# A change to a kernel

A Trainium2 kernel in raw Bass. Each change is traced through the code before it is run; then its result is given, and at the end why.

## The inputs

From the reference program:

~~~python
D_MODEL = 2048
BATCH = 1
SEQ = 256
DEPTH = 1
MEM_LEN = 256
HEAD_DIM = 64
A_WIDTH = 3 * D_MODEL // 8
A_HEADS = A_WIDTH // HEAD_DIM
A_PATTERNS = ((128, 1), (512, 4), (2048, 16))
B_WIDTH = D_MODEL // 4
B_HEADS = B_WIDTH // HEAD_DIM
BLOCK_Q = 128
C_HEADS = 4
C_VW = 3 * D_MODEL // 8
C_DV = C_VW // C_HEADS
C_DK = C_DV // 2
C_KW = C_HEADS * C_DK
C_GATE_RANK = 16
C_GATE_TAU = 16.0
C_CHUNK = 64
MIX_WIDTH = A_WIDTH + B_WIDTH + C_VW
PROJ_SPLITS = (A_WIDTH, A_WIDTH, A_WIDTH, B_WIDTH, B_WIDTH, B_WIDTH, B_HEADS, C_KW, C_KW, C_VW, C_VW, C_GATE_RANK)
PROJ_WIDTH = sum(PROJ_SPLITS)
CROSS_HEADS = 4
CROSS_DH = 128
CROSS_WIDTH = CROSS_HEADS * CROSS_DH
D_FF = ((8 * D_MODEL // 3 + 127) // 128) * 128
CONV_W = 3
REL_BUCKETS = 32
REL_MAX_DIST = 2048
EPS = 1e-6
NSA_HEADS = 8
NSA_KV_GROUPS = 2
NSA_HPG = NSA_HEADS // NSA_KV_GROUPS
NSA_HEAD_DIM = 128
NSA_WIDTH = NSA_HEADS * NSA_HEAD_DIM
NSA_KV_WIDTH = NSA_KV_GROUPS * NSA_HEAD_DIM
CMP_BLOCK = 32
def setup_inputs(seed=0):
    out = dict(first_inputs(seed))
    for name, value in second_inputs(seed + 1).items():
        if name != "x":
            out[name + "_2"] = value
    return out
def setup_inputs(seed=0):
    import zlib
    import numpy as np
    out = dict(_drawn_inputs(seed))
    spreads = {}
    factors = {'mem_norm': 6.445,
     'f_bias': 46.784,
     'c_gate_b': 3.023,
     'norm_cross': 8.0,
     'conv_b': 5.035,
     'ln1_w_2': 4.812,
     'cmp_pe_k_2': 116.183,
     'cmp_pe_v_2': 97.764,
     'gdn_norm_w_2': 22.223,
     'ln2_w_2': 13.176,
     'ln_f_w_2': 21.877,
     'norm_ffn': 3.702,
     'rel_table_2': 10.739,
     'cmp_w1_k_2': 2.686}
    for name, (base, spread) in spreads.items():
        noise = np.random.default_rng([zlib.crc32(name.encode()), seed]).standard_normal(out[name].shape)
        drawn = base * np.exp(spread * noise) if base else spread * noise
        out[name] = jnp.asarray(drawn.astype(out[name].dtype))
    for name, factor in factors.items():
        out[name] = (out[name] * factor).astype(out[name].dtype)
    return out
~~~

## The kernel

This version passes the check below. Parts that the changes do not touch are left out, as marked.

~~~python
import numpy as np
from contextlib import ExitStack
import concourse.bass as bass
from concourse import mybir
F32 = mybir.dt.float32
F32R = mybir.dt.float32r
ACT = mybir.ActivationFunctionType
ALU = mybir.AluOpType
AX = mybir.AxisListType
P = 128
S = 256
TT = S // P
D = 2048
KD = D // P
# ... lines 15 to 17 left out
CH = 512
# ... lines 19 to 21 left out
A_W, A_H, A_D = 768, 12, 64
B_W, B_H = 512, 8
# ... lines 24 to 31 left out
N_H, N_G, N_D = 8, 2, 128
N_CMP, CB, CSTR, CHID = 15, 32, 16, 256
G_H, G_D = 8, 128
FF2 = 8192
P2_KC, P2_VC, P2_Q, P2_KS, P2_KW, P2_VS, P2_VW = 0, 256, 512, 1536, 1792, 2048, 2304
P2_N = 2560
REL = 32
TOE = 384
# ... lines 40 to 44 left out
    four = [4] * 4
# ... lines 46 to 56 left out
def build(nc, t_in, out):
    ctx = ExitStack()
    with ctx:
        def sb(name, shape, dt=F32, c=ctx):
            return c.enter_context(nc.sbuf_tensor(name, shape, dt))
        def sem(name):
            return ctx.enter_context(nc.semaphore(name))
        pe_, act_, dve_ = nc.tensor, nc.scalar, nc.vector
# ... lines 65 to 71 left out
        ident = sb("ident", [P, P])
        tri = sb("tri", [P, TT, S])
        gains = sb("gains", [P, 6, KD])
# ... lines 75 to 78 left out
        wk = [ctx.enter_context(nc.psum_tensor(f"wk{i}", [P, 512], F32)) for i in range(6)]
# ... lines 80 to 82 left out
        toe2 = nc.dram_tensor("toe2_scratch", (P, N_H * TOE), F32, kind="Internal").ap()
# ... lines 84 to 88 left out
        evac = [sem("evac0"), sem("evac1")]
        at_end = {k: sem(f"{k}_stage") for k in ("pe", "act", "dve")}
        landed = {}
        stages = []
# ... lines 93 to 136 left out
            def load(self, e):
                def body(n, first):
                    for j in range(self.ipc):
                        i = self.b + n * self.ipc + j
                        if not (first and self.b + j < RAW):
                            e.wait_ge(lo_ready, (i - RAW + 1) * 2)
                        elif self.b == 0:
                            x_load(e, j)
                        e.dma_start(w_raw[:, (self.slot(n, j)) % RAW, 0:self.cols(j)],
                                    self.w[bass.ds(n * self.ipc + j, 1), :, 0:self.cols(j)].rearrange(
                                        "a p f -> p (a f)")).then_inc(raw_ready[self.slot(n, j) % RAW], 16)
                self.chunks(e, body)
# ... lines 149 to 262 left out
            def pe(self, e):
                def body(n, first):
                    for j in range(self.ipc):
                        self.pe_item(e, n, j, first)
                        if first and ("pe", j) in self.behind:
                            self.behind["pe", j](e)
                        if self.epi and j == 0 and not first:
                            self.epi.pe(e, n - 1)
                    if first and "pe" in self.after_first:
                        self.after_first["pe"](e)
                self.chunks(e, body)
                if self.epi and not self.epi_later:
                    self.epi.pe(e, self.n - 1)
# ... lines 276 to 285 left out
        def rows_to(dst, width=CH, f=ACT.Copy, norm=None):
            def ea(e, n):
                if norm:
                    e.wait_ge(scaled, norm.ready)
                act_.activation(dst[:, 0, bass.ds(n * width, width)], acc[0][:, 0:width], f,
                                scale=norm.inv(0) if norm else 1.0).then_inc(evac[0], 1)
            def ed(e, n, t):
                o = dst[:, t, bass.ds(n * width, width)]
                if norm:
                    dve_.tensor_scalar(o, acc[t][:, 0:width], norm.inv(t), None, ALU.mult).then_inc(evac[t], 1)
                else:
                    dve_.tensor_copy(o, acc[t][:, 0:width]).then_inc(evac[t], 1)
            return ea, ed
# ... lines 299 to 323 left out
        fenced = {k: sem(f"{k}_fence") for k in ("pe", "act", "dve")}
        fences = [0]
        class Together:
# ... lines 327 to 346 left out
            def pieces(self, k, e):
                walks = {}
                for q, i, p in self.order[k]:
                    w = self.work[i]
                    if p == 0:
                        for other in fenced:
                            if other != k and self.after.get(i):
                                e.wait_ge(fenced[other], max(self.through[other][d] for d in self.after[i]))
                        walks[i] = w.walk(k, e)
                    next(walks[i])
                    if p == w.parts - 1:
                        for _ in walks[i]:
                            pass
                        e.drain().then_inc(fenced[k], 1)
# ... lines 361 to 395 left out
        def to_lhs(src, n, hi, lo, kt0=0, gain=None):
# ... lines 397 to 399 left out
            def pe(e):
                for p in range(n // 2):
                    if p >= W:
                        e.wait_ge(turned_lo, base + p - W + 1)
                    for i in (2 * p, 2 * p + 1):
                        for t in range(TT):
                            c = (i % 2) * S + t * P
                            mm = pe_.matmul(wk[p % W][:, c:c + P], src(t, i), ident[:], start=True, stop=True,
                                            is_transpose=True)
                    mm.then_inc(turned, 1)
            def act(e):
                for p in range(n // 2):
# ... lines 412 to 416 left out
                    else:
                        for i in (2 * p, 2 * p + 1):
                            ins = act_.activation(hi[:, kt0 + i, :], b[:, (i % 2) * S:(i % 2 + 1) * S], ACT.Copy,
                                                  scale=gain[:, i:i + 1])
# ... lines 421 to 436 left out
        def turn(name, src, n, hi, lo, kt0=0):
            s = Steps(name, *to_lhs(src, n, hi, lo, kt0))
            s.unmet = True
            s.lhs_from = (turns[0] - n // 2, kt0)
            return s
        tr_done = sem("tr_done")
        tr_out = sem("tr_out")
        tr_groups = [0]
        def to_tiles(pairs, scale=None, banks=None, per=4, ready=None):
            base = tr_groups[0]
            tr_groups[0] += len(pairs)
            banks = banks or (wk[0], wk[1], wk[2], wk[3])
            B = len(banks)
            def pe(e):
                for i, (src, dst) in enumerate(pairs):
                    if ready and i % per == 0:
                        ready(e, i // per)
                    if i >= B:
                        e.wait_ge(tr_out, base + i - B + 1)
                    for t in range(TT):
                        a = src(t)
                        mm = pe_.matmul(banks[i % B][0:a.shape[1], t * P:(t + 1) * P], a, ident[:],
                                        start=True, stop=True, is_transpose=True)
                    mm.then_inc(tr_done, 1)
                    if i % per == per - 1 or i == len(pairs) - 1:
                        yield
            def act(e):
                for i, (src, dst) in enumerate(pairs):
                    e.wait_ge(tr_done, base + i + 1)
                    bank = banks[i % B][0:dst.shape[0], 0:S]
                    if len(dst.shape) == 3:
                        bank = bank.rearrange("p (t c) -> p t c", t=TT)
                    act_.activation(dst, bank, ACT.Copy,
                                    scale=1.0 if scale is None else scale[i]).then_inc(tr_out, 1)
                    if i % per == per - 1 or i == len(pairs) - 1:
                        yield
            parts = -(-len(pairs) // per)
            if parts == 1:
                return (lambda e: list(pe(e))), (lambda e: list(act(e))), None, 1
            return pe, act, None, parts
# ... lines 477 to 500 left out
        class Along:
            def __init__(self, gemm, gain, junk, row=None, turns_=True, hi=h_hi, lo=h_lo, banks=(4, 5), block=None,
                         ready=None):
# ... lines 504 to 520 left out
            def out(self, e, c):
                for t in range(TT):
                    e.wait_ge(evac[t], self.gemm.c + c + 1)
# ... lines 524 to 543 left out
            def turn(self, e, c, pairs=None):
# ... lines 545 to 549 left out
                for p in pairs or (2 * c, 2 * c + 1):
                    if p >= B:
                        e.wait_ge(turned_lo, self.base + p - B + 1)
# ... lines 553 to 611 left out
        def norm_to_lhs(name, src, rows, hi, lo, gain, need=None):
# ... lines 613 to 616 left out
            def pe(e):
                if need:
                    need(e)
                tp(e)
# ... lines 621 to 635 left out
        s_max = sem("s_max")
# ... lines 637 to 656 left out
        def attention(name, units, L, PT, need=None, needs={}, pe_needs={}, v_need=None, scores_first=False):
# ... lines 658 to 805 left out
        def load(e, name, dst, src, after=None):
            if name not in landed:
                landed[name] = sem("in_" + name)
            if after is not None:
                for k in at_end:
                    e.wait_ge(at_end[k], after)
            e.dma_start(dst, src).then_inc(landed[name], 16)
        def got(e, name, loads=1):
            if name not in landed:
                landed[name] = sem("in_" + name)
            e.wait_ge(landed[name], 16 * loads)
        pool_steps = []
        def at(label):
            return [s.name for s in stages].index(label)
        def in_blocks(name, src, n, kt0, lhs_of, ready, each=1, banks=None):
# ... lines 821 to 825 left out
            def pe(e):
                for b in range(blocks):
                    ready(e, b)
                    for p in range(b * each, (b + 1) * each):
                        if p >= B:
                            e.wait_ge(turned_lo, base + p - B + 1)
                        for i in (2 * p, 2 * p + 1):
                            for t in range(TT):
                                c = (i % 2) * S + t * P
                                mm = pe_.matmul(banks[p % B][:, c:c + P], src(t, i), ident[:], start=True, stop=True,
                                                is_transpose=True)
                        mm.then_inc(turned, 1)
                    yield
                yield
# ... lines 840 to 928 left out
        def toe_pe(e):
            got(e, "toe_tables", 6)
            e.wait_ge(turned_lo, Mix.base + 4)
            for i in range(2):
                pe_.matmul(wk[2 + i][0:(A_H, N_H)[i], 0:TOE], trel[i], tw[i], start=True, stop=True).then_inc(toe_mm, 1)
        def toe_dve(e):
            got(e, "toe_tables", 6)
            for i in range(2):
                e.wait_ge(toe_mm, i + 1)
                dve_.tensor_tensor(tsum[i], wk[2 + i][0:(A_H, N_H)[i], 0:TOE], tadd[i], ALU.add).then_inc(toe_out, 1)
# ... lines 939 to 948 left out
            def f(e):
                got(e, f"x{c}")
                for p in (2 * c, 2 * c + 1):
                    if p >= len(wk):
                        e.wait_ge(turned_lo, Mix.base + p - len(wk) + 1)
                    for i in (2 * p, 2 * p + 1):
                        for t in range(TT):
                            o = (i % 2) * S + t * P
                            mm = pe_.matmul(wk[p % len(wk)][:, o:o + P], x[:, t, i * P:(i + 1) * P], ident[:],
                                            start=True, stop=True, is_transpose=True)
                    mm.then_inc(turned, 1)
            return f
        def mix_hi(c):
            def f(e):
                for p in (2 * c, 2 * c + 1):
                    e.wait_ge(turned, Mix.base + p + 1)
                    for i in (2 * p, 2 * p + 1):
                        ins = act_.activation(h_hi[:, i, :], wk[p % len(wk)][:, (i % 2) * S:(i % 2 + 1) * S], ACT.Copy,
                                              scale=gains[:, 0, i:i + 1])
                    ins.then_inc(turned_hi, 1)
            return f
        def mix_lo(c):
            def f(e):
                for p in (2 * c, 2 * c + 1):
                    e.wait_ge(turned_hi, Mix.base + p + 1)
                    for i in (2 * p, 2 * p + 1):
                        ins = dve_.scalar_tensor_tensor(
                            out=h_lo[:, i, :], in0=wk[p % len(wk)][:, (i % 2) * S:(i % 2 + 1) * S],
                            scalar=gains[:, 0, i:i + 1], in1=h_hi[:, i, :].bitcast(F32), op0=ALU.mult,
                            op1=ALU.subtract)
# ... lines 979 to 996 stand in the diff
        stages.append(Steps("start", start_pe, start_act, start_dve))
        stages[-1].unmet = True
        mix = Mix
        lhs = (h_hi, h_lo)
# ... lines 1001 to 1027 left out
        def chunk_out(e, g, n):
            for t in range(TT):
                e.wait_ge(evac[t], g.c + n + 1)
# ... lines 1031 to 1084 left out
        def small1_act(e):
# ... lines 1086 to 1093 left out
            e.wait_ge(scaled, mix.norm.ready)
# ... lines 1095 to 1141 left out
        def toeplitz(e, name, dst, table, heads, at_stage, some=None):
            if name not in landed:
                landed[name] = sem("in_" + name)
            for k in at_stage:
                e.wait_ge(*at_stage[k])
            for h in some or range(heads):
                for c0, w, off in ((0, P, 255), (P, S, 127)):
                    src = bass.AP(tensor=table.tensor, offset=h * TOE + off, ap=[[heads * TOE - 1, P], [1, w]])
                    e.dma_start(dst(h)[:, c0:c0 + w], src).then_inc(landed[name], 16)
# ... lines 1151 to 1399 left out
        wout_ac.lhs_wait = {0: lambda e: e.wait_ge(turned_lo, turn_oc.lhs_from[0] + 3),
                            1: lambda e: e.wait_ge(o_lo, att.lows + 10), 2: lambda e: e.wait_ge(o_lo, att.lows + A_H)}
        wout_b = Gemm("wout_b", (ob1_hi, ob1_lo), 0, None, b_ed)
        wout_b.lhs_wait = {0: lambda e: e.wait_ge(o_lo, att.lows + A_H + B_H)}
# ... lines 1404 to 1456 left out
        co.lhs_wait = {0: lambda e: e.wait_ge(o_lo, att_x.lows + X_H)}
# ... lines 1458 to 1460 left out
            def pe(e):
                for c, part in jobs:
                    if part == 0:
                        a.turn(e, c)
                    yield
# ... lines 1466 to 1485 left out
        works = [toe, mix_rest, small1, turn_c, gla, turn_oc, turn_a, turn_b, att, mem_steps,
                 along_steps(cross, [(c, part) for q, c, part in cross_jobs]), turn_xk, turn_xq, att_x,
                 along_steps(ffn, [(c, part) for q, c, part in ffn_jobs])]
# ... lines 1489 to 1540 left out
        class Hidden:
# ... lines 1542 to 1546 left out
            def pe(self, e, n):
                i = self.base + n
                for t in range(TT):
                    e.wait_ge(evac[t], self.chunk0 + n + 1)
# ... lines 1551 to 1564 left out
            def act(self, e, n, part):
                i, k = self.base + n, self.tiles
                if self.kind == "conv":
# ... lines 1568 to 1574 left out
                    else:
                        e.wait_ge(ep_conv, i + 1)
                        act_.activation(cv[:, 0:k, :], cv[:, 0:k, :], ACT.Silu).then_inc(ep_silu, 1)
# ... lines 1578 to 1614 left out
        def up(name, kind, kt0, ct0, tiles, f, width=CH, norm=None, first=False):
# ... lines 1616 to 1644 left out
        down_b = down("down_b", hidden, 2)
        up_t.hand_epilogue_to(down_b)
        ar.close()
        ar2 = ExitStack()
        oa_hi = sb("oa_hi", [P, 8, S], F32R, ar2)
        oa_lo = sb("oa_lo", [P, 8, S], F32R, ar2)
        sm = sb("sm", [P, 368], F32, ar2)
# ... lines 1652 to 1660 stand in the diff
        pt2 = lp2[:, 2 * TOE:].rearrange("p (a b) -> p a b", a=2)
        tt2f = tt2[:].rearrange("p a b -> p (a b)")
        final = Along(down_b, gains[:, 4, :], sq[:].rearrange("p a b -> p (a b)"), row_nf)
        ln1 = final
# ... lines 1665 to 1671 left out
        win2 = Gemm("win2", lhs, 0, *rows_to(p2, norm=ln1.norm))
        win2.lhs_from = final.lhs_from
# ... lines 1674 to 1679 left out
            def pe(e):
                for q, c, part in jobs:
                    if part == 1:
                        final.turn(e, c)
                    yield
# ... lines 1685 to 1706 left out
        def rescale_dve(e):
# ... lines 1708 to 1817 left out
            dve_.tensor_tensor(kdec_s, gend, grow, ALU.subtract).then_inc(s2_cp, 1)
            yield
# ... lines 1820 to 1833 stand in the diff
        w2c = p2[:, 0, 4 * TOE:2048].rearrange("p (k a c) -> p k a c", k=2, a=2)
        hc = p2[0:30, 1, 4 * TOE:2048].rearrange("p (k c) -> p k c", k=2)
        h_t = misc[:, 304:424].rearrange("p (k a c) -> p k a c", k=2, a=2)
# ... lines 1837 to 1846 stand in the diff
        f_sum, f_hi_s = sem("flat_sum"), sem("flat_hi")
        def flat_dve(e):
            got(e, "small2", 4)
# ... lines 1850 to 1871 left out
        def flat_act(e):
# ... lines 1873 to 1877 left out
            act_.activation(flat_hi[:, 2 * FW:2048], lp2[:, 1100:1100 + 2048 - 2 * FW], ACT.Copy)
# ... lines 1879 to 1896 stand in the diff
                    e.sem_inc(evac[0], 1)
                else:
# ... lines 1899 to 1915 stand in the diff
            e.wait_ge(c_act, 1)
# ... lines 1917 to 1934 stand in the diff
        def z_act(e, n):
            e.wait_ge(x_out, 16)
            z_ea(e, n)
# ... lines 1938 to 1951 stand in the diff
            v = (P2_VS, P2_VW)[i - 1] + g * P
            return Unit(q, tt2[:, (12, 14)[i - 1] + g, :], lambda kt: p2[:, kt, v:v + P], CAUSAL, N_D ** -0.5,
                        bias2(h), **kw)
        def bias2_there(e):
            e.wait_ge(landed["bias2"], 16 * 2 * N_H)
            seen = (P - CB) // CSTR + 1
            for k in range(TT):
                b = bias_c[:, k * 120:(k + 1) * 120].rearrange("p (h n) -> p h n", h=4)
                full = p2[:, k, 0:4 * TOE].rearrange("p (h c) -> p h c", h=4)
                dve_.tensor_copy(b[:, :, 0:seen], full[:, :, CB - 1:P:CSTR])
# ... lines 1962 to 2022 stand in the diff
                            ins.then_inc(v_done, 1)
                    if d < 3:
# ... lines 2025 to 2033 stand in the diff
            return a[:, t, c0:c0 + n * P].rearrange("p (h c) -> p h c", c=P)
        def per_head(v, n):
# ... lines 2036 to 2051 stand in the diff
            for t in range(TT):
                dve_.tensor_scalar(rtn[:, t * 16:t * 16 + 8], rtn[:, t * 16:t * 16 + 8], G_D ** -0.5, None, ALU.mult)
            e.drain()
# ... lines 2055 to 2069 stand in the diff
            be = sm[:, 320:336]
            dve_.tensor_tensor(be, beta, expg, ALU.mult)
            e.drain()
            for t in range(TT):
                dve_.tensor_tensor(heads_of(pg, t, 0, 8), heads_of(pg, t, 1024, 8),
                                   per_head(be[:, t * 8:t * 8 + 8], 8), ALU.mult)
# ... lines 2076 to 2082 stand in the diff
        def rates_pe(e):
            got(e, "lmask2")
# ... lines 2085 to 2091 stand in the diff
            "m_copied", "t", "t_copied", "scores_done")]
        def w4(i):
# ... lines 2094 to 2096 left out
        at_f = tg[:, 20:24, :].rearrange("p a b -> p (a b)")
# ... lines 2098 to 2103 left out
        def delta(b):
            hs = range(4 * b, 4 * b + 4)
            z4, z2, zl, zm = 4 * b, 2 * b, 2 * NL * b, 2 * (NL - 1) * b - 2
            def pe(e):
                for t in range(TT):
                    for o in range(2):
                        for j, h in enumerate(hs):
                            one = ident[0:8, h:h + 1].to_broadcast([8, P])
                            gc, gn = gtt[:, 0, t * P:(t + 1) * P], gtt[:, 1, t * P:(t + 1) * P]
# ... lines 2113 to 2131 left out
                for t in range(TT):
                    e.wait_ge(d_l, z2 + t + 1)
                    for j in range(4):
                        mm = pe_.matmul(bank4[2 * t][:, j, :], LT[t][:, j, :], ident[:], start=True, stop=True,
                                        is_transpose=True)
# ... lines 2137 to 2173 left out
            def dve(e):
# ... lines 2175 to 2197 left out
                for t in range(TT):
# ... lines 2199 to 2202 left out
                    dve_.tensor_tensor(TR[t], bc(ident[:], 4), TR[t], ALU.subtract).then_inc(d_Tc, 1)
# ... lines 2204 to 2218 left out
        def state(b):
# ... lines 2220 to 2252 left out
            def act(e):
# ... lines 2254 to 2264 left out
                act_.activation(heads_of(pg, 1, 2048 + 512 * b, 4), bank4[0], ACT.Copy).then_inc(y_o, 1)
                yield
            def dve(e):
# ... lines 2268 to 2273 left out
                for j, h in hs:
                    o = pg[:, 1, 2048 + h * P:2048 + (h + 1) * P]
                    dve_.scalar_tensor_tensor(out=o, in0=bank4[5][:, j, :], scalar=expg[:, 8 + h:9 + h], in1=o,
# ... lines 2277 to 2284 stand in the diff
                e.wait_ge(gates_out[n % 2], 16 * (n // 2))
            act_.activation(x[:, t, 1024 + (n % 2) * CH:1024 + (n % 2 + 1) * CH], acc[t][:],
# ... lines 2287 to 2293 stand in the diff
                    e.wait_ge(evac[t], merge.c + n + 1)
                e.dma_start(gate_dram[:, :, n * CH:(n + 1) * CH],
# ... lines 2296 to 2301 stand in the diff
        after_gdn = len(stages)
        def gates_back(e):
            for k in at_end:
                e.wait_ge(at_end[k], after_gdn)
            for n in range(merge.n):
# ... lines 2307 to 2312 left out
        def gnorm_act(e):
            for t in range(TT):
                act_.activation(pg[:, t, 1024:2048], pg[:, t, 2048:3072], ACT.Square).then_inc(o_sq, 1)
            yield
            e.wait_ge(o_rt, 1)
            act_.activation(sso, sso, ACT.Sqrt, scale=1.0 / G_D, bias=eps_c[:]).then_inc(o_rt, 1)
            yield
# ... lines 2320 to 2326 stand in the diff
            yield
            for t in range(TT):
                e.wait_ge(o_sq, t + 1)
                ins = dve_.tensor_reduce(sso[:, t * 8:(t + 1) * 8], heads_of(pg, t, 1024, 8), AX.X, ALU.add)
# ... lines 2331 to 2344 left out
        def pa_ed(e, n, t):
# ... lines 2346 to 2348 left out
            dve_.tensor_tensor(g, acc[t][:], g, ALU.mult).then_inc(evac[t], 1)
        def pb_ed(e, n, t):
# ... lines 2351 to 2353 left out
            dve_.tensor_tensor(g, acc[t][:], g, ALU.mult).then_inc(evac[t], 1)
# ... lines 2355 to 2367 left out
        def merged_to(e, k):
            if k == 8:
                e.wait_ge(item_done, pb.b + pb.n * pb.ipc)
# ... lines 2371 to 2375 left out
        def ln2_jobs():
            w0 = pa.n * pa.ipc + pb.n * pb.ipc
            jobs = sorted((w0 + wo.ipc * (c + 1) + part, part, c) for c in range(ln2.blocks) for part in range(2))
            jobs = jobs[:-2]
            def pe(e):
                for q, part, c in jobs:
                    if part == 0:
                        ln2.turn(e, c)
                    yield
# ... lines 2385 to 2394 left out
        along, along_slots = ln2_jobs()
# ... lines 2396 to 2400 left out
        def x_back(e):
            e.wait_ge(fenced["dve"], together.through["dve"][0])
# ... lines 2403 to 2414 left out
        pool_steps.append(lambda e: load(e, "norm_out", row_out[:], t_in["ln_f"].to_broadcast([P, D]),
                                         after=before_f2 + 1))
# ... lines 2417 to 2423 left out
        last = Along(down2, None, sq[:].rearrange("p a b -> p (a b)"), row_out, turns_=False)
# ... lines 2425 to 2441 left out
        def end_act(e):
            last.squares(e, last.blocks - 1)
            e.wait_ge(a_summed, last.sums + 1)
            act_.activation(st[:, 98:100], st[:, 96:98], ACT.Sqrt, scale=1.0 / D, bias=eps_c[:]).then_inc(squared, TT)
            e.wait_ge(scaled, last.first.ready)
            act_.activation(x[:, 1, 0:LEFT], x[:, 1, 0:LEFT], ACT.Copy, scale=last.first.inv(1)).then_inc(y_done[0], 1)
        def end_dve(e):
            e.wait_ge(a_squares, last.gained + last.blocks)
            last.summed(e, 80, 96).then_inc(a_summed, 1)
            e.wait_ge(squared, last.first.base + TT)
# ... lines 2452 to 2455 left out
            dve_.tensor_scalar(x[:, 0, 0:LEFT], x[:, 0, 0:LEFT], last.first.inv(0), None, ALU.mult).then_inc(y_done[0], 1)
            for t in range(TT):
                dve_.scalar_tensor_tensor(out=x[:, t, LEFT:D], in0=x[:, t, LEFT:D], scalar=last.first.inv(t),
                                          in1=row_out[:, LEFT:D], op0=ALU.mult, op1=ALU.mult).then_inc(y_done[1], 1)
        stages.append(Steps("norm_out", None, end_act, end_dve))
        arf.close()
        out_done = sem("out_done")
# ... lines 2463 to 2470 stand in the diff
            e.dma_start(out[:, :, 0:LEFT], x[:, :, 0:LEFT]).then_inc(out_done, 16)
            e.wait_ge(y_done[1], TT)
# ... lines 2473 to 2572 left out
    q, kc, vc, ks, vs, kw, vw, ng, qkv, z, ga, gb = o[:12]
# ... lines 2574 to 2604 left out
    t_in = {k: nc.dram_tensor("in_" + k, v.shape, F32, kind="ExternalInput").ap() for k, v in arrays.items()}
# ... lines 2606 to 2609 left out
~~~

## The check

Each version is built for the chip and then run in the instruction-level simulator with its race detector on. The run must end, and the outputs must be finite and agree with the reference within bounds. A version can fail by a data race, a semaphore race, a deadlock, NaN or inf, wrong values, a read of memory that it has not written, or a refusal by the build. The simulator fills memory that was never written with NaN and refuses most reads of bytes that still belong to an earlier tile.

## Change 1, to the kernel above

~~~diff
--- before.py
+++ after.py
@@ -979,18 +979,18 @@
                     ins.then_inc(turned_lo, 1)
             return f
         def start_pe(e):
-            got(e, "ident")
+            got(e, "constants", 2)
             mix_turn(0)(e)
             mix_turn(1)(e)
         def start_dve(e):
             dve_.memset(ones[:], 1.0)
             dve_.memset(eps_c[:], EPS)
-            got(e, "gains")
+            got(e, "constants", 2)
             for c in range(2):
                 mix_lo(c)(e)
                 Gemm.every[0].make_lo(e, 0, c)
         def start_act(e):
-            got(e, "gains")
+            got(e, "constants", 2)
             for c in range(2):
                 mix_hi(c)(e)
                 Gemm.every[0].make_hi(e, 0, c)
@@ -1652,9 +1652,12 @@
         gtt = sb("gtt", [8, 2, S], F32, ar2)
         arg = ExitStack()
         pg = sb("pg", [P, TT, 3072], F32, arg)
+        argc = ExitStack()
+        cw2 = sb("cw2", [P, 24, 4], F32, argc)
+        cmt = sb("cmt", [P, 2, P], F32, argc)
         arn = ExitStack()
+        tt2 = sb("tt2", [P, 16, S], F32, arn)
         p2 = sb("p2", [P, TT, P2_N], F32, arn)
-        tt2 = sb("tt2", [P, 16, S], F32, arn)
         lp2 = sb("lp2", [P, 4 * TOE], F32, arn)
         misc = sb("misc", [P, 1024], F32, arn)
         l2 = lp2[:, 0:2 * TOE].rearrange("p (a b) -> p a b", a=2)
@@ -1820,14 +1823,9 @@
         small2 = Steps("small2", small2_pe, small2_act, small2_dve, 1 + QUARTERS)
         small2b = Steps("small2b", small2b_pe, small2b_act, small2b_dve, 5)
         def turn2(name, chunk, first, tiles):
-            pe, act, dve, parts = to_tiles([
-                ((lambda t, c=first + i * P: p2[:, t, c:c + P]), tt2[:, tile, :]) for i, tile in enumerate(tiles)])
-            def pe_after(e):
-                for t in range(TT):
-                    e.wait_ge(evac[t], win2.c + chunk + 1)
-                return pe(e)
-            return Steps(name, pe_after, act, dve, parts)
-        after_turn2 = len(stages) + 1
+            return Steps(name, *to_tiles([
+                ((lambda t, c=first + i * P: p2[:, t, c:c + P]), tt2[:, tile, :]) for i, tile in enumerate(tiles)],
+                ready=lambda e, part: chunk_out(e, win2, chunk + part)))
         def bias2(h):
             return p2[:, h // 4, (h % 4) * TOE:(h % 4 + 1) * TOE]
         pe_t = misc[:, 240:304].rearrange("p (k r) -> p k r", k=2)
@@ -1837,10 +1835,11 @@
         kc_t = misc[:, 424:454]
         vc_r = misc[0:N_CMP, 512:768].rearrange("p (g c) -> p g c", g=2)
         def nsa_pool(e):
-            load(e, "w2c", w2c, t_in["w2c"], after=after_turn2)
-            toeplitz(e, "bias2", bias2, toe2, N_H, {k: (at_end[k], after_turn2) for k in at_end})
+            turned_k = {k: (fenced[k], second.through[k][W_TK]) for k in fenced}
+            toeplitz(e, "bias2", bias2, toe2, N_H, turned_k)
+            load(e, "w2c", w2c, t_in["w2c"])
+        pool_steps.append(nsa_pool)
         pool_steps.append(spill_x)
-        pool_steps.append(nsa_pool)
         flat_hi = oa_hi[:].rearrange("p a b -> p (a b)")
         flat_lo = oa_lo[:].rearrange("p a b -> p (a b)")
         FW = 960
@@ -1879,18 +1878,15 @@
             yield
         z_rows = x[:, :, 0:1024]
         along, along_slots = along_final()
-        w0 = down_b.n * down_b.ipc
-        stages.append(Together("down_b+win2", [down_b, win2], [
+        small2_works = [
             along, small2, turn2("turn_kv_c", 0, P2_KC, range(8, 12)), Steps("flat", None, flat_act, flat_dve, 2),
-            small2b, turn2("turn_q", 2, P2_Q, range(0, 8)), turn2("turn_k", 3, P2_KS, range(12, 16)),
-            Steps("rescale", None, None, rescale_dve, 2)],
-            [along_slots, [w0 + 4, w0 + 5, w0 + 5, w0 + 6, w0 + 6], [w0 + 5], [w0 + 7, w0 + 8],
-             [w0 + 7, w0 + 8, w0 + 9, w0 + 10, w0 + 11], [w0 + 13, w0 + 14], [w0 + 17], [w0 + 18, w0 + 19]],
-            {1: [0], 2: [0], 3: [1, 2], 4: [1], 5: [2, 3], 6: [5], 7: [0]}))
+            small2b, turn2("turn_q", 1, P2_Q, range(0, 8)), turn2("turn_k", 3, P2_KS, range(12, 16)),
+            Steps("rescale", None, None, rescale_dve, 2)]
         class Compress(Gemm):
             def tile(self, a, kt, t):
                 c = self.kt0 + kt * 30
                 return a[:, c:c + P]
+        cmp = []
         for k, name in enumerate(("cmp_k", "cmp_v")):
             def ed(e, n, t, k=k):
                 if t == 0:
@@ -1899,17 +1895,20 @@
                     dve_.tensor_copy(hc[:, k, :], acc[1][0:30, 0:CHID]).then_inc(evac[1], 1)
             g = Compress(name, (flat_hi, flat_lo), k * FW, None, ed)
             g.tiles = range(1, 2)
-            stages.append(g)
-        c_act, c_tr, c_ht, c_mm = [sem(n) for n in ("cmp_gelu", "cmp_turned", "cmp_hidden", "cmp_out")]
+            cmp.append(g)
+        c_act, c_tr, c_ht, c_mm, c_done = [sem(n) for n in (
+            "cmp_gelu", "cmp_turned", "cmp_hidden", "cmp_out", "cmp_copied")]
         def cmp_act(e):
+            e.wait_ge(evac[1], cmp[1].c + 1)
             act_.activation(hc, hc, ACT.Gelu_apprx_tanh).then_inc(c_act, 1)
             yield
             e.wait_ge(c_tr, 1)
-            act_.activation(h_t.rearrange("p k a c -> p (k a c)"), wk[0][:, 0:120], ACT.Copy).then_inc(c_ht, 1)
+            act_.activation(h_t.rearrange("p k a c -> p (k a c)"), wk[5][:, 0:120], ACT.Copy).then_inc(c_ht, 1)
             yield
             e.wait_ge(c_mm, 1)
-            act_.activation(kc_t, wk[1][:, 0:30], ACT.Copy)
-            act_.activation(vc_r, wk[2][0:N_CMP, 0:256].rearrange("p (g c) -> p g c", g=2), ACT.Copy)
+            act_.activation(kc_t, wk[5][:, 128:158], ACT.Copy)
+            act_.activation(vc_r, wk[5][0:N_CMP, 256:512].rearrange("p (g c) -> p g c", g=2),
+                            ACT.Copy).then_inc(c_done, 1)
             yield
         def cmp_pe(e):
             yield
@@ -1917,18 +1916,18 @@
             for k in range(2):
                 for a in range(2):
                     c = (2 * k + a) * 30
-                    mm = pe_.matmul(wk[0][:, c:c + 30], hc[:, k, a * P:(a + 1) * P], ident[0:30, 0:30],
+                    mm = pe_.matmul(wk[5][:, c:c + 30], hc[:, k, a * P:(a + 1) * P], ident[0:30, 0:30],
                                     start=True, stop=True, is_transpose=True)
             mm.then_inc(c_tr, 1)
             yield
             e.wait_ge(c_ht, 1)
             got(e, "w2c")
             for a in range(2):
-                pe_.matmul(wk[1][:, 0:30], w2c[:, 0, a, :], h_t[:, 0, a, :], start=a == 0, stop=a == 1)
+                pe_.matmul(wk[5][:, 128:158], w2c[:, 0, a, :], h_t[:, 0, a, :], start=a == 0, stop=a == 1)
             for g in range(2):
                 for a in range(2):
-                    mm = pe_.matmul(wk[2][0:N_CMP, g * P:(g + 1) * P], h_t[:, 1, a, g * N_CMP:(g + 1) * N_CMP],
-                                    w2c[:, 1, a, :], start=a == 0, stop=a == 1)
+                    mm = pe_.matmul(wk[5][0:N_CMP, S + g * P:S + (g + 1) * P],
+                                    h_t[:, 1, a, g * N_CMP:(g + 1) * N_CMP], w2c[:, 1, a, :], start=a == 0, stop=a == 1)
             mm.then_inc(c_mm, 1)
             yield
         z_ea, z_ed = rows_to(z_rows, norm=ln1.norm)
@@ -1938,14 +1937,14 @@
         def z_dve(e, n, t):
             e.wait_ge(x_out, 16)
             z_ed(e, n, t)
-        stages.append(Together("z+compress", [Gemm("z", lhs, 0, z_act, z_dve)],
-                               [Steps("compress", cmp_pe, cmp_act, None, 3)], [0, 2, 4]))
+        z = Gemm("z", lhs, 0, z_act, z_dve)
+        compress = Steps("compress", cmp_pe, cmp_act, None, 3)
         def branch(h, i):
             g = h // 4
             q = tt2[:, h, :]
             def gate(qt):
                 return gate3[:, qt * 24 + h * 3 + i:qt * 24 + h * 3 + i + 1]
-            kw = dict(gate=gate, first=i == 0, last=i == 2, hi=oa_hi[:, h, :], lo=oa_lo[:, h, :])
+            kw = dict(gate=gate, first=i == 1, last=i == 0, hi=oa_hi[:, h, :], lo=oa_lo[:, h, :])
             if i == 0:
                 return Unit(q, kc_t[:, g * N_CMP:(g + 1) * N_CMP], lambda kt: vc_r[:, g, :], [(0, [0]), (1, [0])],
                             N_D ** -0.5, bias_c[:, h * 30:(h + 1) * 30], kw=N_CMP, **kw)
@@ -1962,61 +1961,65 @@
                 dve_.memset(b[:, :, seen:N_CMP], NEG)
                 dve_.tensor_copy(b[:, :, N_CMP:2 * N_CMP], full[:, :, P + CB - 1:TOE:CSTR])
             e.drain()
-        nsa = attention("attention_nsa", [branch(h, i) for h in range(N_H) for i in range(3)], l2, pt2, bias2_there)
-        last_item = 6 * 4 - 1
-        beside = [min(i, last_item) for i in range(nsa.parts)]
-        stages.append(Together("nsa+win2g", [Gemm("win2g", lhs, 0, *rows_to(pg, norm=ln1.norm))], [nsa],
-                               [(beside, [min(q + 1, last_item) for q in beside])]))
+        nsa = attention("attention_nsa", [branch(h, i) for h in range(N_H) for i in (1, 2, 0)], l2, pt2, bias2_there,
+                        pe_needs={2: lambda e: e.wait_ge(c_done, 1)}, v_need=lambda e: chunk_out(e, win2, 4))
+        win2g = Gemm("win2g", lhs, 0, *rows_to(pg, norm=ln1.norm))
         arn.close()
         argt = ExitStack()
         tg = sb("tg", [P, 24, S], F32, argt)
         wg = sb("wg", [P, 11, 512], F32, argt)
-        cw2 = sb("cw2", [P, 24, 4], F32, argt)
-        cmt = sb("cmt", [P, 2, P], F32, argt)
         wgf = wg[:].rearrange("p a b -> p (a b)")
         lmask2 = tg[:, 16:20, :].rearrange("p a b -> p (a b)").rearrange("p (l i) -> p l i", l=8)
-        before_conv = len(stages) - 1
         def conv_pool(e):
-            load(e, "cw2", cw2[:], t_in["conv2"], after=before_conv)
-            load(e, "cmt", cmt[:], t_in["cmt"])
-            load(e, "gn", gn_bc, t_in["gdn_norm"].to_broadcast([P, P]))
+            load(e, "conv2", cw2[:], t_in["conv2"])
+            load(e, "conv2", cmt[:], t_in["cmt"])
+            load(e, "conv2", gn_bc, t_in["gdn_norm"].to_broadcast([P, P]))
         pool_steps.append(conv_pool)
         gn_bc = tri[:, 1, 0:P]
-        v_tr, v_first, v_done = sem("qkv_turned"), sem("conv_first"), sem("conv_all")
+        v_tr, v_first, v_done, v_silu = sem("qkv_turned"), sem("conv_first"), sem("conv_all"), sem("conv_silu")
+        conv_banks = (wk[5], wk[0], wk[1])
+        CONV = 12
+        def conv_bank(i):
+            return conv_banks[(i // 2) % 3][:, (i % 2) * S:(i % 2 + 1) * S]
         def conv_pe(e):
-            for i in range(24):
-                if i >= 4:
-                    e.wait_ge(v_done, i - 3)
-                for t in range(TT):
-                    mm = pe_.matmul(wk[i % 4][:, t * P:(t + 1) * P], pg[:, t, i * P:(i + 1) * P], ident[:],
-                                    start=True, stop=True, is_transpose=True)
-                mm.then_inc(v_tr, 1)
-                if i % 2:
-                    yield
+            for p in range(CONV):
+                if p % 2 == 0:
+                    chunk_out(e, win2g, p // 2)
+                if p == 1:
+                    e.wait_ge(s_max, nsa.ub + 3 * N_H)
+                if p >= 3:
+                    e.wait_ge(v_done, 2 * p - 4)
+                for i in (2 * p, 2 * p + 1):
+                    for t in range(TT):
+                        mm = pe_.matmul(conv_bank(i)[:, t * P:(t + 1) * P], pg[:, t, i * P:(i + 1) * P], ident[:],
+                                        start=True, stop=True, is_transpose=True)
+                    mm.then_inc(v_tr, 1)
+                yield
             yield
         def conv_act(e):
-            got(e, "cw2")
-            for i in range(26):
-                if i < 24:
-                    e.wait_ge(v_tr, i + 1)
-                    act_.activation(tg[:, i, :], wk[i % 4][:, 0:S], ACT.Copy, scale=cw2[:, i, 3:4]).then_inc(v_first, 1)
-                if i % 6 == 1 and i > 6:
-                    k = i // 6 - 1
-                    e.wait_ge(v_done, 6 * k + 6)
-                    act_.activation(tg[:, 6 * k:6 * k + 6, :], tg[:, 6 * k:6 * k + 6, :], ACT.Silu)
-                if i == 25:
+            got(e, "conv2", 3)
+            for p in range(CONV + 1):
+                for i in (2 * p, 2 * p + 1):
+                    if p < CONV:
+                        e.wait_ge(v_tr, i + 1)
+                        act_.activation(tg[:, i, :], conv_bank(i), ACT.Copy, scale=cw2[:, i, 3:4]).then_inc(v_first, 1)
+                if p >= 2 and p % 2 == 0:
+                    e.wait_ge(v_done, 2 * p)
+                    four = tg[:, 2 * p - 4:2 * p, :]
+                    act_.activation(four, four, ACT.Silu).then_inc(v_silu, 1)
+                if p == CONV:
+                    chunk_out(e, z, 1)
                     act_.activation(z_rows, z_rows, ACT.Silu)
-                if i % 2:
-                    yield
+                yield
         def conv_dve(e):
-            got(e, "cw2")
+            got(e, "conv2", 3)
             for i in range(0, 24, 2):
                 for k in range(2):
                     e.wait_ge(v_first, i + k + 1)
                 for d in range(1, 4):
                     for k in range(2):
                         a = tg[:, i + k, d:S]
-                        ins = dve_.scalar_tensor_tensor(out=a, in0=wk[(i + k) % 4][:, 0:S - d],
+                        ins = dve_.scalar_tensor_tensor(out=a, in0=conv_bank(i + k)[:, 0:S - d],
                                                         scalar=cw2[:, i + k, 3 - d:4 - d], in1=a, op0=ALU.mult,
                                                         op1=ALU.add)
                         if d == 3:
@@ -2025,9 +2028,13 @@
                         e.drain()
                 yield
             yield
-        gdn = [Steps("conv2", conv_pe, conv_act, conv_dve, 13)]
-        gdn.append(Steps("rows2", *to_tiles([
-            ((lambda t, i=i: tg[:, i, t * P:(t + 1) * P]), pg[:, :, i * P:(i + 1) * P]) for i in range(24)])))
+        def bank_halves(*banks):
+            return [b[:, c:c + S] for b in banks for c in (0, S)]
+        conv2 = Steps("conv2", conv_pe, conv_act, conv_dve, CONV + 1)
+        rows2_base = tr_groups[0]
+        rows2 = Steps("rows2", *to_tiles([
+            ((lambda t, i=i: tg[:, i, t * P:(t + 1) * P]), pg[:, :, i * P:(i + 1) * P]) for i in range(24)],
+            banks=bank_halves(wk[2], wk[3], wk[4]), ready=lambda e, part: e.wait_ge(v_silu, part + 1)))
         n_sq, n_rt, n_qk = sem("qk_squared"), sem("qk_root"), sem("qk_unit")
         ssn, rtn = sm[:, 256:288], sm[:, 288:320]
         def heads_of(a, t, c0, n):
@@ -2036,16 +2043,23 @@
             return v.unsqueeze(2).to_broadcast([P, n, P])
         def unit_act(e):
             for t in range(TT):
+                if t == 0:
+                    e.drain()
                 act_.activation(wgf[:, t * 2048:(t + 1) * 2048], pg[:, t, 0:2048], ACT.Square).then_inc(n_sq, 1)
+                yield
             e.wait_ge(n_rt, 1)
             act_.activation(ssn, ssn, ACT.Sqrt, bias=eps_c[:]).then_inc(n_rt, 1)
+            yield
+            yield
         def unit_dve(e):
             for t in range(TT):
                 e.wait_ge(n_sq, t + 1)
                 ins = dve_.tensor_reduce(ssn[:, t * 16:(t + 1) * 16],
                                          wgf[:, t * 2048:(t + 1) * 2048].rearrange("p (h c) -> p h c", c=P), AX.X,
                                          ALU.add)
-            ins.then_inc(n_rt, 1)
+                if t:
+                    ins.then_inc(n_rt, 1)
+                yield
             e.wait_ge(n_rt, 2)
             dve_.reciprocal(rtn, ssn)
             e.drain()
@@ -2055,15 +2069,20 @@
             for t in range(TT):
                 a = heads_of(pg, t, 0, 16)
                 dve_.tensor_tensor(a, a, per_head(rtn[:, t * 16:(t + 1) * 16], 16), ALU.mult)
+                yield
+        unit2 = Steps("unit2", None, unit_act, unit_dve, 4)
+        def value_dve(e):
+            e.wait_ge(tr_out, rows2_base + 24)
+            for t in range(TT):
                 b = heads_of(pg, t, 2048, 8)
                 dve_.tensor_tensor(b, b, per_head(beta[:, t * 8:t * 8 + 8], 8), ALU.mult)
-        gdn.append(Steps("unit2", None, unit_act, unit_dve))
-        after_conv = {k: fences[0] + 2 for k in fenced}
-        gdn.append(Steps("turn_qk", *to_tiles([
-            ((lambda t, i=i: pg[:, t, i * P:(i + 1) * P]), tg[:, i, :]) for i in range(16)])))
+        value2 = Steps("value2", None, None, value_dve)
+        turn_qk = Steps("turn_qk", *to_tiles([
+            ((lambda t, i=i: pg[:, t, i * P:(i + 1) * P]), tg[:, i, :]) for i in range(16)],
+            banks=bank_halves(wk[4], wk[5], wk[0], wk[1])))
         def lmask_pool(e):
-            for k, n in after_conv.items():
-                e.wait_ge(fenced[k], n)
+            for k in fenced:
+                e.wait_ge(fenced[k], second.through[k][W_ROWS])
             load(e, "lmask2", lmask2, t_in["lmask"])
         pool_steps.append(lmask_pool)
         def rates_dve(e):
@@ -2076,7 +2095,6 @@
             e.drain()
             k0 = heads_of(pg, 0, 1024, 8)
             dve_.tensor_tensor(k0, k0, per_head(kdec_s[:, 0:8], 8), ALU.mult)
-            got(e, "cmt")
             e.wait_ge(pairs_turned, 1)
             dve_.tensor_copy(pair_rows, wk[4][:, 0:P])
             e.drain()
@@ -2085,7 +2103,7 @@
             pe_.matmul(wk[4][:, 0:P], lmask2[:, 0, :], ident[:], start=True, stop=True,
                        is_transpose=True).then_inc(pairs_turned, 1)
         pairs_turned, pair_rows = sem("pair_mask_turned"), lmask2[:, 7, :]
-        gdn.append(Steps("rates", rates_pe, None, rates_dve))
+        rates = Steps("rates", rates_pe, None, rates_dve)
         NL = 7
         d_e, d_m, d_x, d_l, d_lt, d_ltc, d_qk, d_c, d_M, d_Mc, d_T, d_Tc, d_at = [sem("delta_" + n) for n in (
             "exponents", "masked", "decays", "gram_scaled", "l_turned", "l_copied", "scores", "level", "m",
@@ -2277,8 +2295,7 @@
                                               op0=ALU.mult, op1=ALU.add)
                 yield
             return Steps(f"state{b}", pe, act, dve, 4)
-        for b in range(2):
-            gdn += [delta(b), state(b)]
+        delta0, state0, delta1, state1 = [f(b) for b in range(2) for f in (delta, state)]
         gates_out = [sem("gates_out0"), sem("gates_out1")]
         def gate_ea(e, n, t):
             if n >= 2 and t == 0:
@@ -2287,7 +2304,34 @@
                             ACT.Sigmoid, scale=ln1.norm.inv(t)).then_inc(evac[t], 1)
         merge = Gemm("merge", lhs, 0, gate_ea, None)
         merge.both_act = True
-        stages.append(Together("gdn+merge", [merge], gdn))
+        I_2, I_G = down_b.n * down_b.ipc, down_b.n * down_b.ipc + 36
+        works = small2_works + [compress, nsa, conv2, rows2, unit2, value2, turn_qk, rates, delta0, state0, delta1,
+                                state1]
+        (W_FINAL, W_S2, W_TKV, W_FLAT, W_S2B, W_TQ, W_TK, W_SCALE, W_CMP, W_NSA, W_CONV, W_ROWS, W_UNIT, W_VAL, W_TQK,
+         W_RATES, W_D0, W_ST0, W_D1, W_ST1) = range(len(works))
+        def from_(first, *offsets):
+            return [first + o for o in offsets]
+        def delta_slots(first, later):
+            levels = [first + 2 + i // 2 for i in range(2, 2 * NL)]
+            return ([first - later] + [first + 1, first + 2] + levels, [first, first + 1, first + 2] + levels)
+        n0 = I_2 + 29
+        second = Together("second_block", [down_b, win2] + cmp + [z, win2g, merge], works, [
+            along_slots, from_(I_2, 4, 5, 5, 6, 6), ([I_2 + 5], [I_2 + 6]), from_(I_2, 7, 8),
+            (from_(I_2, 7, 8, 9, 11, 12), from_(I_2, 7, 8, 9, 10, 12)), (from_(I_2, 10, 13), from_(I_2, 11, 14)),
+            ([I_2 + 17], [I_2 + 18]), from_(I_2, 18, 19), (from_(I_2, 29, 29, 30), from_(I_2, 29, 30, 31)),
+            (list(range(n0, n0 + 28)), list(range(n0 + 1, n0 + 29))),
+            (from_(I_G, 17, 18, 19, 20, 21, 22, 22, 23, 23, 24, 24, 25, 26),
+             from_(I_G, 18, 19, 20, 21, 22, 23, 23, 24, 24, 25, 25, 26, 27)),
+            (from_(I_G, 21, 23, 24, 25, 26, 28), from_(I_G, 22, 24, 25, 26, 27, 29)),
+            from_(I_G, 27, 28, 29, 30), [I_G + 30],
+            (from_(I_G, 31, 31, 32, 32), from_(I_G, 32, 32, 33, 33)), [I_G + 33],
+            delta_slots(I_G + 34, 1), from_(I_G, 43, 43, 44, 44), delta_slots(I_G + 45, 0),
+            from_(I_G, 54, 54, 55, 55)],
+            {W_S2: [W_FINAL], W_TKV: [W_FINAL], W_FLAT: [W_S2, W_TKV], W_S2B: [W_S2], W_TQ: [W_TKV], W_TK: [W_TQ],
+             W_SCALE: [W_FINAL], W_NSA: [W_TK, W_S2B], W_TQK: [W_UNIT, W_CONV], W_RATES: [W_TQK, W_VAL],
+             W_D0: [W_TQK, W_VAL], W_ST0: [W_D0], W_D1: [W_ST0], W_ST1: [W_D1]})
+        cmp[0].lhs_wait = {0: lambda e: [e.wait_ge(fenced[k], second.through[k][W_FLAT]) for k in ("act", "dve")]}
+        stages.append(second)
         def gates_pool(e):
             for n in range(merge.n):
                 for t in range(TT):
@@ -2296,6 +2340,7 @@
                             x[:, :, 1024 + (n % 2) * CH:1024 + (n % 2 + 1) * CH]).then_inc(gates_out[n % 2], 16)
         pool_steps.append(gates_pool)
         argt.close()
+        argc.close()
         ob_hi = sb("ob_hi", [P, 8, S], F32R, arg)
         ob_lo = sb("ob_lo", [P, 8, S], F32R, arg)
         gm = sb("gm", [P, TT, 2 * D], F32, arg)
@@ -2320,7 +2365,6 @@
             yield
             yield
         def gnorm_dve(e):
-            got(e, "gn")
             for t in range(TT):
                 z = heads_of(z_rows, t, 0, 8)
                 dve_.tensor_tensor(z, z, bc(gn_bc, 8), ALU.mult)
@@ -2463,8 +2507,8 @@
         block = ctx.enter_context(nc.Block())
         @block.sync
         def _(e):
-            load(e, "ident", ident[:], t_in["ident"])
-            load(e, "gains", gains[:], t_in["gains"])
+            load(e, "constants", ident[:], t_in["ident"])
+            load(e, "constants", gains[:], t_in["gains"])
             for g in Gemm.every:
                 g.load(e)
             e.wait_ge(y_done[0], TT)
~~~

### Trace

1. Hunks in order.
- `start_*`: `ident` and `gains` share semaphore "constants", target 32.
- Memory: `cw2` and `cmt` move into `argc`, before `arn`; `tt2` now precedes `p2`.
- `turn2`: per-part `ready`; `turn_q` starts at chunk 1.
- `nsa_pool` waits on `second`'s fences and runs before `spill_x`.
- Compress: everything in `wk[5]`, new `c_done`.
- NSA: branch order 1, 2, 0, with `pe_needs` and `v_need`.
- Conv: banks `wk[5]`, `wk[0]`, `wk[1]` in halves, new `v_silu`.
- `rows2` and `turn_qk`: `bank_halves`. `unit2` is split and `value2` is new.
- One `Together("second_block")` carries new slots and dependencies.
- "conv2" counts three loads; the `got` calls for `cmt` and `gn` go.

2. Constants. Two DMAs add 16 each, and `got(e, "constants", 2)` waits for 32, their whole total. An intermediate split cannot satisfy it. The same holds for "conv2": `cw2`, `cmt` and `gn_bc` make 48, and both `conv_act` and `conv_dve` wait for 48. The later DVE readers of `cmt` and `gn_bc` follow `conv_dve` on the same queue, so the removed waits are covered.

3. Layout, as bytes from the `arn` base. `tt2` takes 0..16384, `p2` 16384..36864, `lp2` ends at 43008 and `misc` at 47104. On top, `tg` takes 0..24576 and `wg` 24576..47104. So `tg` tile i over `tt2` is tile i for i < 16, and tiles 16..23 lie on `p2[:, 0, 0:2048]`. The span is as before; only 1408 bytes moved in front.

4. Does conv overwrite live NSA data? ACT writes tiles 0 and 1 after `v_tr`, which PE posts after the earlier score matmuls; those tiles are queries of heads 0 and 1, long consumed at slot I_G+17 = I_2+53. From p = 1 PE waits `s_max` at `nsa.ub + 24`, so all 24 units have had their scores read, including the bias tables under tiles 16..21. `w2c`, under tiles 22 and 23, was read by compress. Closed by `e.wait_ge(s_max, nsa.ub + 3 * N_H)`.

5. `turn2` chunks. `P2_Q` = 512, eight tiles, covers columns 512..1535, chunks 1 and 2; `ready` asks for chunk 1 for part 0 and 2 for part 1. `P2_KS` = 1536, four tiles, is chunk 3 in one part. Banks `wk[0..3]` pass between groups through the W_TKV, W_TQ, W_TK chain. These counts agree.

6. Compress in one bank. PE transposes into columns 0..119 and posts `c_tr`. ACT copies and posts `c_ht`. PE then writes 128..157 and 256..511 and posts `c_mm`; ACT reads after it. Each group is finished before the next starts in an overlapping zero region, and engines alternate. Sound.

7. Conv waits. PE pair p reuses the bank of p−3 and waits `v_done >= 2p-4`: p = 3 waits 2, p = 11 waits 18. The two tiles of p−3 are 2p−6 and 2p−5, so the count is right. For p = 11 at slot I_G+24, DVE index 8 supplies it at the same slot, from ACT index 8 at 24 and PE index 8 at 23; no cycle appears in the printed slots. `v_silu`: ACT at p = 2 waits `v_done >= 4` and posts 1; p = 12 waits 24 and posts 6. `rows2` part 0 wants 1 and part 5 wants 6.

8. Who shares a bank inside one conv pair? `conv_bank(0)` is `wk[5][:, 0:256]` and `conv_bank(1)` is `wk[5][:, 256:512]`, both in one 2 KiB bank. PE runs:
`for i in (2 * p, 2 * p + 1): ... mm.then_inc(v_tr, 1)`.
The increment comes after each tile, not after the pair. ACT runs `e.wait_ge(v_tr, i + 1)` and then reads `conv_bank(i)`. With i = 0, `v_tr` = 1 lets ACT read `wk[5]` columns 0..255 while PE goes straight on to the two transposes of tile 1 into columns 256..511. Nothing makes PE wait for ACT: the `v_done` wait stands before the pair only, and `v_first` is waited on by DVE alone. Both touch all four quadrants.

9. Is that a fault although the columns are disjoint? The Trainium skill's PSUM page states that a TensorE write and a ScalarE read of the same bank and quadrant collide even at disjoint columns, raise `PSUM_COLLISION` and mostly return wrong data. The guard has to be by bank and quadrant. The replaced code gave tile i the bank `wk[i % 4]`, so tile i+1 was in another bank. The half-bank users `mix_turn` and `to_lhs` put `mm.then_inc(turned, 1)` after both halves. The change thus removes the separation.

10. Does DVE add to it? `conv_dve` waits for both `v_first` counts of a pair before reading, so ACT has left the bank, and PE's return waits for `v_done`. Only the PE/ACT pair is open here.

11. `rows2` repeats it. `bank_halves(wk[2], wk[3], wk[4])` gives tiles 0 and 1 the halves of `wk[2]`. `to_tiles` posts `tr_done` per tile, ACT reads tile 0 at `base + 1`, and PE writes tile 1 with no wait, since the first `tr_out` wait is at i = 6. At i = 10 PE waits `tr_out >= base + 5`: tile 4 has been copied, but ACT may still be reading tile 5 in the other half of `wk[4]`. `turn_qk` has the same form with eight halves.

12. `rows2` also has no entry in the dependency map. Its first write to `wk[2]` at I_G+21 waits only on `v_silu`, while NSA's last ACT/DVE part is also at I_G+21. The NSA bank use is left out, so this stays undecided.

13. `unit2`: `rows2` parts 0..3 are on ACT at 22, 24, 25 and 26, and the first square is at 27 after `e.drain()`. `value_dve` waits `rows2_base + 24`. `lmask` waits on the W_ROWS fences. `turn_qk` waits on W_UNIT and W_CONV. All of these hold.

14. Weighing. Counts, aliasing and slots close where printed. The open fault is unordered PE writes and ACT reads in one PSUM bank: first met in conv at p = 0 and again in `rows2` and `turn_qk`. It follows from plain program order, as PE proceeds immediately. The forecast is a race report for a PSUM bank conflict; the residual doubt is whether the detector judges by bank or by bytes.

Verdict before the run: it fails with a data race (chance of passing: 31 in 100).

### Result

The version failed with a data race.

~~~text
PsumBankConflict: PSUM bank conflict (core 0): Activation READ(wk5) and the earlier PE WRITE(wk5) both use PSUM bank 7, partitions 0-31, and nothing orders them: the earlier instruction is PE instruction #7435 and engine Activation is only synchronized with PE instructions through #7433.
Prior Instruction I-8003 :  PE Matmult out=[dt.float32@wk5_set+384:[[512, 128], [1, 128]]] in=[dt.float32@ident_set:[[128, 128], [1, 128]], dt.float32@pg_set+3200:[[6144, 128], [1, 128]]] start_tensor_calc=True stop_tensor_calc=True is_transpose=True tile_size=(128, 128) tile_position=(0, 0)  update:S[qkv_turned]++1
Current Instruction I-14621 : ACT Activation wait:S[qkv_turned]>=1 out=[dt.float32@tg_set:[[6144, 128], [1, 256]]] in=[dt.float32@wk5_set:[[512, 128], [1, 256]], 0, dt.float32@cw2_set+3:[[96, 128], [1, 1]], 0] func=ActivationFunctionType.Copy  update:S[conv_first]++1
~~~

## Trying a fix

Steps 8 and 11. PE #7435 is the I-8003 transpose at wk5+384, tile 1's second half; I-14621 waits only for qkv_turned>=1, which tile 0 posts at #7433. Both tiles of a half-bank pair must be written before ACT reads, and both copied before PE returns, including rows2 and turn_qk.

~~~diff
--- before.py
+++ after.py
@@ -443,5 +443,5 @@
         tr_out = sem("tr_out")
         tr_groups = [0]
-        def to_tiles(pairs, scale=None, banks=None, per=4, ready=None):
+        def to_tiles(pairs, scale=None, banks=None, per=4, ready=None, share=1):
             base = tr_groups[0]
             tr_groups[0] += len(pairs)
@@ -453,5 +453,5 @@
                         ready(e, i // per)
                     if i >= B:
-                        e.wait_ge(tr_out, base + i - B + 1)
+                        e.wait_ge(tr_out, base + i // share * share - B + share)
                     for t in range(TT):
                         a = src(t)
@@ -463,5 +463,5 @@
             def act(e):
                 for i, (src, dst) in enumerate(pairs):
-                    e.wait_ge(tr_done, base + i + 1)
+                    e.wait_ge(tr_done, base + i // share * share + share)
                     bank = banks[i % B][0:dst.shape[0], 0:S]
                     if len(dst.shape) == 3:
@@ -2002,5 +2002,5 @@
                 for i in (2 * p, 2 * p + 1):
                     if p < CONV:
-                        e.wait_ge(v_tr, i + 1)
+                        e.wait_ge(v_tr, 2 * p + 2)
                         act_.activation(tg[:, i, :], conv_bank(i), ACT.Copy, scale=cw2[:, i, 3:4]).then_inc(v_first, 1)
                 if p >= 2 and p % 2 == 0:
@@ -2035,5 +2035,5 @@
         rows2 = Steps("rows2", *to_tiles([
             ((lambda t, i=i: tg[:, i, t * P:(t + 1) * P]), pg[:, :, i * P:(i + 1) * P]) for i in range(24)],
-            banks=bank_halves(wk[2], wk[3], wk[4]), ready=lambda e, part: e.wait_ge(v_silu, part + 1)))
+            banks=bank_halves(wk[2], wk[3], wk[4]), ready=lambda e, part: e.wait_ge(v_silu, part + 1), share=2))
         n_sq, n_rt, n_qk = sem("qk_squared"), sem("qk_root"), sem("qk_unit")
         ssn, rtn = sm[:, 256:288], sm[:, 288:320]
@@ -2080,5 +2080,5 @@
         turn_qk = Steps("turn_qk", *to_tiles([
             ((lambda t, i=i: pg[:, t, i * P:(i + 1) * P]), tg[:, i, :]) for i in range(16)],
-            banks=bank_halves(wk[4], wk[5], wk[0], wk[1])))
+            banks=bank_halves(wk[4], wk[5], wk[0], wk[1]), share=2))
         def lmask_pool(e):
             for k in fenced:
~~~

ACT now waits for a whole pair, and PE re-enters a bank only after both copies. Pairs never straddle a part of four, and 24 and 16 tiles are even, so no wait reaches into a later part. Other to_tiles calls keep their counts. The remaining risk is a hidden second fault: likely the handover of wk[0..4] from the attention, whose bank use is left out, or the overlap of tg and wg with its data. Chance of passing: 66 in 100.

The patched version passed the check.

The patched version passed in the simulator; it was not run on a chip. The patch cures the fault: ACT waits for both halves and PE for both copies. It gives up only overlaps of PE writes with ACT reads in one bank: a copy beside its partner's transposes, and PE's return beside the second copy. Those overlaps are the fault itself. PE's repeated wait at odd `i` adds no order. The pass does not prove the `rows2` and `turn_qk` hunks singly. The forecast rightly says "likely" of the left-out attention.

## Why change 1 failed

The deciding rule comes from the message and the Trainium skill's PSUM page: two engines in one bank and quadrant must be ordered even at disjoint columns. Before the change, `wk[i % 4]` gave neighbouring tiles different banks, so a count per tile was enough.

A chip would be exposed too: by that page, overlapping access raises `PSUM_COLLISION` and mostly gives wrong reads. Not run.

The trace in hindsight. The forecast was right, and step 8 decided it. In step 7, "For p = 11 at slot I_G+24" is false: index 11 of the PE list is I_G+25. DVE index 8, at I_G+24, therefore comes one slot earlier, not "at the same slot"; no harm to the finding.

Step 11's further fault in `rows2` and `turn_qk` is real in the code, though the failing run stopped before it; the patched version removes it with `share=2`. The result settles step 14's doubt: the detector judges by bank. Step 12's open question concerns slots and a dependency map that the patch leaves alone, and the patched version passed the simulator. Steps 4 and 12 rest partly on left-out attention lines.

To carry over. When a change packs two tiles into halves of one PSUM bank, check that every access by one engine is ordered against every access by another engine in the same bank and quadrant. One way is a consumer's wait that covers both writes and a bank reuse that waits for both reads. Counts that were right for one tile per bank may no longer order the bank.
